# Transformer trunk: pooling, attention, gated FFN and gated embedding stages

A Trainium2 kernel in Tile, and a series of changes to it. Each change is traced through the code, then its result is given.

The kernel runs one trunk layer over 1056 tokens: pooling and attention mixers, a gated FFN and a gated embedding, with the FP32 operands of each `gemm` split into a high and a low part so that three TensorE products replace one. The FFN is built from sums of quarter blocks. A lead-in of 36 rounds (`ahead`) stores partial products to `p_d`, 22 `chunk` calls finish the gate and up products, and `down` runs seven more over spilled operands. Most weights arrive over `nc.sync` and are split on ScalarE and VectorE into the eight `wp` slots, activations share 28 `a` slots, and PSUM holds single banks first and four two-bank pairs later. Generator chains (`ffn_steps`, `alpha_steps`, `beta_steps`) emit vector work between products. The scheduler derives semaphores from the data accesses, while `keep_in_program_order` and NoSync edges fix selected orders.

## The inputs

The reference program's inputs, by name, type and shape:

~~~text
x_prompt: float32 [1, 1024, 1024]
x_sample: float32 [8, 4, 1024]
p_prompt: float32 [1, 1, 1024, 256]
p_sample: float32 [1, 8, 4, 256]
cache_k: float32 [1, 8, 128, 2, 64]
cache_v: float32 [1, 8, 128, 2, 64]
state_pool: float32 [1, 8, 15, 512]
norm_mix_pre: float32 [1, 1024]
norm_mix_post: float32 [1, 1024]
norm_ffn_pre: float32 [1, 1024]
norm_ffn_post: float32 [1, 1024]
w_in: float32 [1, 1024, 1280]
w_out: float32 [1, 1024, 1024]
attn_sinks: float32 [1, 8]
w_pool: float32 [1, 4, 128, 128]
pool_scale: float32 [1, 512]
w_gate: float32 [1, 1024, 2816]
w_up: float32 [1, 1024, 2816]
w_down: float32 [1, 2816, 1024]
w_ple: float32 [1, 256, 1024]
w_ple_gate: float32 [1, 1024, 1024]
~~~

## The kernel

This version passes the check below. Parts that the changes do not touch are left out, as marked.

~~~python
from contextlib import ExitStack
import numpy as np
import concourse.bass as bass
import concourse.tile as tile
from concourse import mybir
from concourse._compat import with_exitstack
from concourse.masks import make_identity
F32 = mybir.dt.float32
F32R = mybir.dt.float32r
AF = mybir.ActivationFunctionType
ALU = mybir.AluOpType
AX = mybir.AxisListType
NOSYNC = mybir.DependencyInfo(mybir.DependencyClass.NoSync, mybir.DependencyReason.DATA)
P = 128
D = 1024
KC = D // P
SEQ = 1024
NDEC, DSEQ = 8, 4
T = SEQ + NDEC * DSEQ
G = 3
N = T // G
NS = (N,) * G
OFF = tuple(N * g for g in range(G + 1))
NX = N
TB = 3
WIN = 128
NB = SEQ // WIN
PW = (2, 4, 8, 16)
PST = 15
FFC = 22
SLAB = 2
NSLAB = FFC // SLAB
QN = T // 4
HN = 2 * QN
PITCH = 320
PARTS = {0: ((1, 0, 0, 352),), 1: ((0, 352, 0, 176), (1, 352, 176, 176)), 2: ((0, 0, 0, 352),)}
FIRST = 14
LOOK = 4
PLE = 256
EPS = 1e-6
NEG = -1.0e30
UPRE = 16
UEXT = PST + DSEQ
ULEN = UPRE + SEQ + NDEC * UEXT
W_PAIRS = 4
W_RAW = 3
ROWS = 11
WARM = 8
A_SLOTS = 28
@with_exitstack
def trunk_kernel(
# ... lines 52 to 71 left out
    cv,
    st,
    y_o,
    kp_o,
# ... lines 76 to 81 left out
):
    nc = tc.nc
    te, ve, se, ge = nc.tensor, nc.vector, nc.scalar, nc.gpsimd
    cpool = ctx.enter_context(tc.tile_pool(name="cpool", bufs=1))
    wpool = ctx.enter_context(tc.tile_pool(name="wpool", bufs=1))
    apool = ctx.enter_context(tc.tile_pool(name="apool", bufs=1))
    spool = ctx.enter_context(tc.tile_pool(name="spool", bufs=2))
    singles = ExitStack()
    psum = [singles.enter_context(tc.tile_pool(name="psum", bufs=8, space=bass.MemoryType.PSUM))]
    dpool = ctx.enter_context(tc.tile_pool(name="dpool", bufs=1, space=bass.MemoryType.DRAM))
    cnt = [0]
    def nm(s):
        cnt[0] += 1
        return f"{s}{cnt[0]}"
    def act_tile(shape, dt=F32, s="a"):
        return apool.tile(shape, dt, tag="a", bufs=A_SLOTS, name=nm(s))
    def half(g, dt=F32, s="h"):
        return act_tile([P, 4, NS[g]], dt, s)
    pinned = [False]
    def mt(out, src):
        ins = te.transpose(out, src, ident)
        if pinned[0]:
            tc.keep_in_program_order(ins)
    def mm(*args, **kw):
        ins = te.matmul(*args, **kw)
        if pinned[0]:
            tc.keep_in_program_order(ins)
    def pair():
        return psum[0].tile([P, 2, 512], F32, tag="p", name=nm("b"))
    def bank():
        return psum[0].tile([P, 512], F32, tag="b", name=nm("b"))
    def tmp(n, s="t", dt=F32):
        return spool.tile([P, n], dt, tag="row", bufs=ROWS, name=nm(s), padded_shape=[P, HN])
    def row(s="r"):
        return tmp(HN, s).rearrange("p (i n) -> p i n", n=QN)
    def runs(dt=F32, s="f"):
        return act_tile([P, 4, PITCH], dt, s)[:, :, :QN]
    def by_chunk(a):
        return a.rearrange("p (c i) n -> p c i n", i=2)
    def const(shape, src=None, s="c", dt=F32):
        t = cpool.tile(shape, dt, name=nm(s))
        if src is not None:
            nc.scalar.dma_start(t, src)
        return t
    gn = const([P, 4, KC], gains)
    psc, skp, skd = const([P, 4]), const([P, 8]), const([P, 2])
    ident = const([P, P])
# ... lines 129 to 135 left out
    plan = []
    fixed = [False]
    kept = [False]
    def keep(ins):
        if kept[0]:
            tc.keep_in_program_order(ins)
        return ins
    def fix(ins):
        if fixed[0]:
            tc.keep_in_program_order(ins)
    def split(hi, lo, src):
        fix(se.copy(hi, src))
        fix(ve.tensor_tensor(lo, src, hi.bitcast(F32), op=ALU.subtract))
    raws, pairs = {}, {}
    in_a = set()
    queued = []
    def queue(ins):
        if queued and queued[0] is not None:
            tc.add_manual_dep(ins.ins, queued[0], NOSYNC, reason="order of loads")
        if queued:
            queued[0] = ins.ins.name
    def w_load(j):
        if j >= len(plan) or j in raws:
            return
        src, shape = plan[j]
        t = act_tile(shape) if j in in_a else wpool.tile(shape, F32, tag="wr", bufs=W_RAW, name=nm("wr"))
        queue(keep(nc.sync.dma_start(t, src)))
        raws[j] = t
    def w_tile(shape, s):
        return wpool.tile(shape, F32R, tag="wp", bufs=2 * W_PAIRS, name=nm(s))
    def w_split(j, home=None):
        if j >= len(plan) or j in pairs:
            return
        w_load(j)
        shape = plan[j][1]
        hi, lo = (home(shape, F32R) if home else w_tile(shape, s) for s in ("wh", "wl"))
        split(hi, lo, raws[j])
        pairs[j] = (hi, lo)
    def weights(j, ahead=W_PAIRS - 1):
        for i in range(j, j + ahead + 1):
            w_split(i)
            w_load(i + 1)
        return pairs[j]
    def add_plan(src, shape):
        plan.append((src, shape))
        return len(plan) - 1
    U0 = [add_plan(w_in[6 + c], [P, KC, P]) for c in range(4)]
    WK = add_plan(w_in[0], [P, KC, P])
    WV = add_plan(w_in[1], [P, KC, P])
    WQ = [add_plan(w_in[2 + c], [P, KC, P]) for c in range(4)]
    WOP = [add_plan(w_out_a[1, j], [P, 4, 256]) for j in range(2)]
    WOA, WO = [], []
# ... lines 188 to 190 left out
    ITEMS = []
    def item(kind, *js):
        ITEMS.append((kind, js))
        return len(ITEMS) - 1
    def direct_item(src, shape):
        return item("direct", add_plan(src, shape))
    def row_plan(c, i):
        return add_plan(w_gu[c, i], [P, KC, P])
    AHEAD = [(c, (0,)) for c in range(FIRST)]
    AHEAD += [(c, (1,)) for c in range(FIRST)]
    AHEAD += [(c, (0, 1)) for c in range(FIRST, FFC)]
    WA = [item("direct", row_plan(c, 0)) for c, _ in AHEAD]
    WG = []
# ... lines 204 to 207 left out
    SETS = [list(range(i, min(i + 2, NSLAB))) for i in range(0, NSLAB, 2)]
    DOWN = ("P1", "P2", "S2", "S3", "P4", "S1", "S4")
    PLAIN = {"P1": "11", "P2": "12", "P4": "22"}
    DFORM = ("S3", "S1", "S2", "S4")
    OPERAND = {"P1": "B11", "P2": "B21", "P4": "T4", "S2": "T2", "S3": "T3", "S1": "T1", "S4": "B22"}
    WDN = {}
    down_d = [dpool.tile([P, len(ps), 4, 512], F32, name=nm("dd")) for ps in SETS]
    def down_quarter(q, e):
        ps = SETS[e]
        r, c = int(q[1]) - 1, int(q[0]) - 1
        return w_dn[ps[0] : ps[0] + len(ps), c, :, r, :].rearrange("s p n -> p s n")
    for k in DOWN:
        for e, ps in enumerate(SETS):
            if k in PLAIN:
                src = down_quarter(PLAIN[k], e)
            else:
                src = down_d[e][:, :, DFORM.index(k), :]
            WDN[k, e] = direct_item(src, [P, len(ps), 512])
    PAIRS = ((5, 4), (7, 6), (1, 0), (3, 2))
    FORMS = ("S2", "S4", "S3", "S1")
    LATE = ("S4", "S1", "S2", "S3", "P4")
    gate_d = [dpool.tile([P, 4, 2, 512], F32, name=nm("gd")) for _ in range(4)]
# ... lines 230 to 241 left out
    made = {}
    until = [len(WA)]
    def plans(kind, js):
        return () if kind == "loaded" else js[:1] if kind == "half" else js
    def half_tile(j, k):
        t = w_tile([P, KC, P], "w2")
        hl = t[:, 0:4, :], t[:, 4:8, :]
        split(*hl, raws[j][:, k : k + 4, :])
        return hl
    def need(k, ahead=LOOK):
        for i in range(len(made), max(k + 1, min(k + ahead + 1, until[0]))):
            kind, js = ITEMS[i]
            if kind == "loaded":
                made[i] = w_tile([P, 2, 512], "wf")
                queue(nc.sync.dma_start(made[i].bitcast(F32), js[0]))
                continue
            for j in plans(kind, js):
                w_load(j)
            if kind == "direct":
                w_split(js[0], act_tile if i == WE[1] else None)
                made[i] = pairs[js[0]]
            else:
                made[i] = half_tile(*js)
            for kind, js in ITEMS[i + 1 : min(i + 3, until[0])]:
                for j in plans(kind, js):
                    w_load(j)
        return made[k]
    now, dve = [0.0], [0.0]
    chains = []
    share = [0.6]
    def step(ch):
        try:
            load, wait = next(ch[0])
        except StopIteration:
            chains.remove(ch)
            return
        dve[0] = max(dve[0], now[0]) + load / share[0]
        ch[1] = dve[0] + wait
    def turn(n):
        now[0] += n
        for ch in [ch for ch in chains if ch[2]] or list(chains):
            while ch in chains and ch[1] <= now[0]:
                step(ch)
    def chain(steps, wait=0, alone=False):
        chains.append([steps, now[0] + wait, alone])
    def finish(ch_list):
        for ch in ch_list:
            for _ in ch[0]:
                pass
            chains.remove(ch)
    def gemm(ps, ops, start=True, stop=True, onto=False):
        last = len(ops) - 1
        kw = dict(skip_group_check=True) if onto else {}
        start = start and not onto
        for i, (wh, wl, xh, xl) in enumerate(ops):
            mm(ps, wh, xh, start=start and i == 0, stop=False, **kw)
            mm(ps, wh, xl, start=False, stop=False, **kw)
            mm(ps, wl, xh, start=False, stop=stop and i == last, **kw)
            turn(3 * ps.shape[-1] / N)
    def ops8(w, xs):
        wh, wl = w
        return [
            (wh[:, k, :], wl[:, k, :], xs[k // 4][0][:, k % 4, :], xs[k // 4][1][:, k % 4, :])
            for k in range(KC)
        ]
    ordered = [True]
    def order(ins):
        if ordered[0]:
            tc.keep_in_program_order(ins)
    summed = []
    def rstd_steps(acc, wait=8, refine=10):
        n = acc.shape[1]
        hl = [tmp(n, "hl", F32R) for _ in range(2)]
        order(se.copy(hl[0], acc))
        order(ve.tensor_tensor(hl[1], acc, hl[0].bitcast(F32), op=ALU.subtract))
        summed.append(n)
        yield 4, wait
        if n == HN:
            ps = pair()[:, :, :QN]
            two = [ps[:, i, :] for i in range(2)]
        else:
            ps = bank()[:, :n]
            two = [ps]
        m = n // len(two)
        for i, v in enumerate(two):
            for h in range(2):
                mm(v, mean_r, hl[h][:, i * m : (i + 1) * m], start=h == 0, stop=h == 1)
        sq, low = tmp(n, "sq"), tmp(n, "lw")
        def like_ps(a):
            return a.rearrange("p (i n) -> p i n", n=m) if len(two) > 1 else a
        order(se.activation(like_ps(acc), ps, AF.Abs_reciprocal_sqrt, bias=epst))
        order(se.activation(sq, acc, AF.Square))
        order(se.activation(low, acc, AF.Identity, scale=-0.5))
        yield 0, refine
        order(ve.scalar_tensor_tensor(like_ps(sq), ps, epst, like_ps(sq), op0=ALU.add, op1=ALU.mult))
        order(ve.scalar_tensor_tensor(acc, sq, 3.0, low, op0=ALU.subtract, op1=ALU.mult))
        return acc
    def acc_tile(g):
        return tmp(NS[g], "acc")
    def sum_halves(sqs, g, pin=lambda ins: ins):
        a, b = sqs
        add = pin(ve.tensor_tensor(a, a, b, op=ALU.add))
        if g == 1:
            order(add)
        pin(ve.tensor_tensor(a[:, 0:2, :], a[:, 0:2, :], a[:, 2:4, :], op=ALU.add))
        acc = acc_tile(g)
        pin(ve.tensor_tensor(acc, a[:, 0, :], a[:, 1, :], op=ALU.add))
        return acc
    def bc4(r):
        return r.unsqueeze(1).to_broadcast([P, 4, r.shape[1]])
    def load(dst, src):
        tc.keep_in_program_order(nc.sync.dma_start(dst, src))
    tc.keep_in_program_order(se.activation(const([P, 1]), epst, AF.Abs_reciprocal_sqrt))
# ... lines 355 to 357 left out
    xr = {}
    def x_load(g, h, n=1):
        xr[g, h] = half(g, s="xr")
        for c in range(0, 4, 4 // n):
            cs = slice(c, c + 4 // n)
            k = slice(4 * h + c, 4 * h + c + 4 // n)
            load(xr[g, h][:, cs, :], x[:, k, OFF[g] : OFF[g + 1]])
    xs, acc1, r1 = [[None] * 2 for _ in range(G)], [None] * G, [None] * G
    def x_operand(g, h, behind=False):
        t = xr[g, h]
        hi, lo = half(g, F32R), half(g, F32R)
# ... lines 369 to 376 left out
    def x_squares(g):
        sqs = [xr[g, h] for h in range(2)]
        for t in sqs:
            fix(se.activation(t, t, AF.Square))
        acc1[g] = sum_halves(sqs, g)
    def u_load(c, h):
        j = U0[c]
        if h == 0:
            shape = plan[j][1]
            raws[j] = act_tile(shape) if c == 3 else wpool.tile(shape, F32, tag="wr", bufs=W_RAW, name=nm("wr"))
        load(raws[j][:, 4 * h : 4 * h + 4, :], plan[j][0][:, 4 * h : 4 * h + 4, :])
    def u_split(c, h):
        j = U0[c]
        if h == 0:
            pairs[j] = w_tile(plan[j][1], "wh"), w_tile(plan[j][1], "wl")
        split(*(t[:, 4 * h : 4 * h + 4, :] for t in pairs[j]), raws[j][:, 4 * h : 4 * h + 4, :])
# ... lines 393 to 421 left out
    wpl = wpool.tile([P, 4, P], F32, tag="wr", bufs=W_RAW, name="wpl")
    nc.sync.dma_start(wpl, w_pool)
    mixp, mixa = [None] * G, [None] * G
    def mix_tiles(g):
        return half(g, F32R, "mh"), half(g, F32R, "ml")
# ... lines 427 to 435 left out
    def toks(a, g):
        lo, hi = UPRE + OFF[g], UPRE + min(SEQ, OFF[g + 1])
        parts = [(a[:, lo:hi], slice(0, hi - lo))]
        if hi - lo < NS[g]:
            d = a[:, UPRE + SEQ : ULEN].rearrange("p (b t) -> p b t", t=UEXT)
            parts.append((d[:, :, PST:], slice(hi - lo, NS[g])))
        return parts
    def like(a, v):
        return a.rearrange("p (b t) -> p b t", t=DSEQ) if len(v.shape) == 3 else a
# ... lines 445 to 449 left out
    def u_decode(c):
        return us[c][:, UPRE + SEQ : ULEN].rearrange("p (b t) -> p b t", t=UEXT)
# ... lines 452 to 468 left out
    def u_evict(c, g):
        for v, cols in toks(us[c], g):
            ve.tensor_tensor(v, like(ups[c, g][:, cols], v), like(r1[g][:, cols], v), op=ALU.mult)
    def u_norm(steps, g):
        try:
            next(steps)
        except StopIteration as e:
            r1[g] = e.value
# ... lines 477 to 538 left out
    def u_mix(c):
        for g in range(G):
            ps = bank()
            hi, lo = mixp[g][0][:, c, :], mixp[g][1][:, c, :]
            gemm(ps[:, : NS[g]], [(wplh[:, c, :], wpll[:, c, :], hi, lo)])
            gc = psc[:, c : c + 1]
            se.activation(hi, ps[:, : NS[g]], AF.Identity, scale=gc)
            ve.scalar_tensor_tensor(lo, ps[:, : NS[g]], gc, hi.bitcast(F32), op0=ALU.mult, op1=ALU.subtract)
# ... lines 547 to 566 left out
    QS = P + DSEQ
# ... lines 568 to 606 left out
    def softmax(t, nh, scale, sk, nsk):
        mx = spool.tile([P, nh], F32, tag="mx", name=nm("mx"))
        ve.tensor_reduce(mx, t, axis=AX.X, op=ALU.max)
        nmx = spool.tile([P, nh], F32, tag="nmx", name=nm("nmx"))
        ve.scalar_tensor_tensor(nmx, mx, -scale, nsk, op0=ALU.mult, op1=ALU.min)
        es = spool.tile([P, nh], F32, tag="es", name=nm("es"))
        ve.tensor_tensor(es, sk, nmx, op=ALU.add)
        se.activation(es, es, AF.Exp)
        sm = spool.tile([P, nh], F32, tag="sm", name=nm("sm"))
# ... lines 616 to 623 left out
    def m4(i, n=4):
        return am[:, i, :].unsqueeze(1).to_broadcast([P, n, WIN])
    def v4(a):
        return a.rearrange("p (c k) -> p c k", k=WIN)
# ... lines 628 to 694 left out
    NK = WIN + NDEC * DSEQ
# ... lines 696 to 711 left out
    def dturned(t):
        pt = act_tile([P, 4, P])
        ps = bank()
        for kv in range(2):
            mt(ps[:, kv * P : (kv + 1) * P], t[:, kv, :WIN])
            mt(ps[: NDEC * DSEQ, (2 + kv) * P : (3 + kv) * P], t[:, kv, WIN:])
        two = ps.rearrange("p (k r) -> p k r", r=P)
        ve.tensor_copy(pt[:, 0:2, :], two[:, 0:2, :])
        ve.tensor_copy(pt[: NDEC * DSEQ, 2:4, :], two[: NDEC * DSEQ, 2:4, :])
        return pt
# ... lines 722 to 735 left out
    def out_pool(m, g):
        wh, wl = weights(WOP[m // 2], 1)
        cols = slice((m % 2) * P, (m % 2 + 1) * P)
        ps = bank()
        hi, lo = mixp[g]
        gemm(ps[:, : NS[g]], [(wh[:, k, cols], wl[:, k, cols], hi[:, k, :], lo[:, k, :]) for k in range(4)])
        se.copy(ys[g][0][:, m, :], ps[:, : NS[g]])
    acc = [acc_tile(g) for g in range(G)]
    def squares_into(acc_g, src, first):
        if first:
            se.activation(acc_g, src, AF.Square)
        else:
            sq = tmp(src.shape[-1], "sq")
            se.activation(sq, src, AF.Square)
            ve.tensor_tensor(acc_g, acc_g, sq, op=ALU.add)
    def out_attn(m, g):
        wh, wl = weights(WOA[g != 2][m // 2], 1)
        cols = slice((m % 2) * P, (m % 2 + 1) * P)
        ps = bank()
        hi, lo = mixa[g]
        gemm(ps[:, : NS[g]], [(wh[:, k, cols], wl[:, k, cols], hi[:, k, :], lo[:, k, :]) for k in range(4)])
        yv = ys[g][0][:, m, :]
        ve.tensor_tensor(yv, yv, ps[:, : NS[g]], op=ALU.add)
        squares_into(acc[g], yv, m == 0)
        se.activation(yv, yv, AF.Identity, scale=gn[:, 1, m : m + 1])
    def out_proj(m, g):
        w = weights(WO[g != 2][m], 0)
        ps = bank()
        if ys[g][1] is None:
            ys[g][1] = half(g, s="y")
        gemm(ps[:, : NS[g]], ops8(w, [mixa[g], mixp[g]]))
        se.activation(ys[g][1][:, m - 4, :], ps[:, : NS[g]], AF.Identity, scale=gn[:, 1, m : m + 1])
        squares_into(acc[g], ps[:, : NS[g]], False)
    fill = [(out_pool, m, g) for m in range(4) for g in (2, 0, 1)]
    fill += [(out_attn, m, 2) for m in range(4)] + [(out_proj, m, 2) for m in range(4, KC)]
    def filler(n):
        for _ in range(n):
            if fill:
                f, *at = fill.pop(0)
                f(*at)
# ... lines 776 to 809 left out
    x1d = [[dpool.tile([P, 4, HN], F32, name=nm("x1d")) for _ in range(2)] for _ in range(2)]
    raw = [[None] * 2 for _ in range(2)]
    fx, ready = {}, set()
    def ffn_steps(g):
# ... lines 814 to 823 left out
        for h in range(2):
            for b, to, lo, n in PARTS[g]:
                nc.sync.dma_start(x1d[b][h][:, :, to : to + n], x1[g][h][:, :, lo : lo + n])
            for c in range(4):
                k = 4 * h + c
                for b, to, lo, n in PARTS[g]:
                    if raw[b][h] is None:
                        raw[b][h] = [runs(s="fr") for _ in range(2)]
                    while n:
# ... lines 833 to 856 left out
    def sum_steps(to, first, second):
        (b11, b21), (b12, b22) = first, second
        def sums(out, a, b):
            for t in range(2):
                ve.tensor_tensor(out[t], a[t], b[t], op=ALU.subtract)
        def keep(key, src):
            to[key] = [[runs(F32R, "fh") for _ in range(2)] for _ in range(2)]
            for t in range(2):
                split(to[key][0][t], to[key][1][t], src[t])
# ... lines 866 to 868 left out
        yield 16, 0
        keep("B22", b22)
        yield 16, 0
        sums(b22, b22, b11)
# ... lines 873 to 875 left out
        for key, src in (("T4", b21), ("T2", b22), ("T3", b12), ("T1", b11)):
            keep(key, src)
            yield 16, 0
    def operand(key, i=None):
        while (key not in fx) if i is None else ((key, i) not in ready):
            step(chains[0])
        return fx[key]
    pinned[0] = True
    chain(ffn_steps(2), 16, alone=True)
    for m in range(4):
        for g in (1, 0):
# ... lines 887 to 889 left out
    for m in range(4, KC):
        out_proj(m, 1)
    chain(ffn_steps(1), 19, alone=True)
    for m in range(4, KC):
        out_proj(m, 0)
        need(0, m - 4)
    chain(ffn_steps(0), 19)
    share[0] = 0.6
    spilled = {}
    evens = []
    def stage(key, pair_, src):
        spilled[key, pair_] = dpool.tile([P, 2, QN], F32, name=nm("xd"))
        keep(nc.sync.dma_start(spilled[key, pair_], src))
    def chunk_put(c, h0, h1):
        def sub(out, a, b):
            keep(ve.tensor_tensor(out, a, b, op=ALU.subtract))
        pair_, slot = c // SLAB, c % SLAB
        if slot == 0:
            stage("B11", pair_, h0)
            yield
            t1 = row("t1")
            sub(t1, h1, h0)
            stage("T1", pair_, t1)
            evens[:] = t1, h1
            return
        t1, b12 = evens
        stage("B21", pair_, h0)
        stage("B22", pair_, h1)
        yield
        t2, t4 = row("t2"), row("t4")
        sub(t2, h1, t1)
        stage("T2", pair_, t2)
        sub(t4, h0, t2)
        stage("T4", pair_, t4)
        sub(b12, h1, b12)
        stage("T3", pair_, b12)
    def quarter_sums(a1, a2):
        a11, a12, a21, a22 = a1[:, 0:4, :], a1[:, 4:8, :], a2[:, 0:4, :], a2[:, 4:8, :]
        for out, a, b, op in (
            (a22, a21, a22, ALU.add),
            (a21, a11, a21, ALU.subtract),
            (a11, a22, a11, ALU.subtract),
            (a12, a12, a11, ALU.subtract),
        ):
            keep(ge.tensor_tensor(out, a, b, op=op))
    w_forms = {}
    def w_raws(c):
        if c < FFC:
            for j in WG[c]:
                w_load(j)
    def w_half(c):
        if c < FFC:
            w_forms[c] = {"P4": half_tile(WG[c][1], 4)}
    def w_split2(c, i):
        if c < FFC:
            hl = w_tile([P, KC, P], "sh"), w_tile([P, KC, P], "sl")
            split(*hl, raws[WG[c][i]])
            for h, k in enumerate((("S2", "S4"), ("S3", "S1"))[i]):
                w_forms[c][k] = quarter(hl, h)
    def ops4(w, x, i):
        at = [(k // 2, 2 * (k % 2) + i) for k in range(4)]
        return [
            (w[0][:, k, :], w[1][:, k, :], x[0][t][:, j, :], x[1][t][:, j, :]) for k, (t, j) in enumerate(at)
        ]
    def product(w, x, onto=None):
        ps = pair()[:, :, :QN] if onto is None else onto
        for i in range(2):
            gemm(ps[:, i, :], ops4(w, x, i), onto=onto is not None)
        return ps
    def add(out, a, b, op=ALU.add):
        keep(ve.tensor_tensor(out, a, b, op=op))
    def quarter(w, h):
        return tuple(t[:, 4 * h : 4 * h + 4, :] for t in w)
    p_d = [dpool.tile([P, 2, 2, QN], F32, name=nm("pd")) for _ in range(FFC)]
    second = []
    lag = [0]
    def ahead(w, c, i):
        lag[0] += 1
        while len(second) > (4 if lag[0] < 5 else 1):
            second.pop(0)()
        wg = need(w)
        ps = bank()[:, :QN]
        gemm(ps, ops4(quarter(wg, 0), operand("B11", i), i))
        st = row("st")
        se.copy(st[:, 0, :], ps)
        def rest():
            gemm(ps, ops4(quarter(wg, 1), operand("B21", i), i), onto=True)
            se.copy(st[:, 1, :], ps)
            nc.sync.dma_start(p_d[c][:, :, i, :], st)
        second.append(rest)
    parts = {}
    def part_load(c):
        if c < FFC:
            parts[c] = act_tile([P, 2, 2, QN], s="p")
            keep(nc.sync.dma_start(parts[c], p_d[c]))
    sums = []
    def sums_on(n=1):
        if not sums:
            sums.append(down_sums())
        for _ in range(n):
            next(sums[0], None)
    unput = []
    flow = {}
    def chunk(c):
        kept[0] = fixed[0] = True
        p = parts.pop(c)
        p1, c11 = p[:, 0], p[:, 1]
        w = w_forms.pop(c)
        w_raws(c + 2)
        part_load(c + 1)
        if c + 1 < FFC:
            quarter_sums(*(raws[j] for j in WG[c + 1]))
        put = iter(())
        if unput:
            last, h0, h1, c12 = unput.pop()
            keep(se.activation(c12, c12, AF.Silu))
        keep(se.activation(c11, c11, AF.Silu))
        s2 = product(w["S2"], operand("T2"))
        if c:
            add(h1, h1, c12, ALU.mult)
            put = chunk_put(last, h0, h1)
            next(put, None)
        add(p1, p1, s2)
        sums_on(2 + c % 2)
        for _ in put:
            pass
        u4 = row("u4")
        add(u4, p1, product(w["S4"], operand("B22")))
        u3 = row("u3")
        add(u3, p1, product(w["S3"], operand("T3")))
        if c == FFC - 2:
            sums_on(4 * NSLAB)
        if c == FFC - 1:
            need(WDN["P1", 0], 0)
        w_split2(c + 1, 0)
        c21 = row("c21")
        add(c21, u3, product(w["P4"], operand("T4")))
        add(c21, c21, c11, ALU.mult)
        if c == FFC - 1:
            for n in range(2):
                x_split(n)
        w_split2(c + 1, 1)
        w_half(c + 2)
        if c == FFC - 1:
            x_split(2)
        p5 = product(w["S1"], operand("T1"))
        add(u3, u3, p5)
        add(u4, u4, p5)
        unput.append((c, c21, u3, u4))
        if c == FFC - 1:
            keep(se.activation(u4, u4, AF.Silu))
            add(u3, u3, u4, ALU.mult)
            for _ in chunk_put(c, c21, u3):
                pass
        kept[0] = fixed[0] = False
    os_ = [[None] * 2 for _ in range(2)]
    x2 = [[None] * 2 for _ in range(2)]
    x2d = [[dpool.tile([P, 4, HN], F32, name=nm("x2d")) for _ in range(2)] for _ in range(2)]
    pls = [None] * 2
    acc3 = [None] * 2
    def by_row(a):
        return a.rearrange("p (i n) -> p i n", n=QN)
    def half_squares(o):
        sqs = [runs(s="sq") for _ in range(2)]
        for sq, y in zip(sqs, o):
            se.activation(sq, y, AF.Square)
        add(sqs[0], sqs[0], sqs[1])
        return sqs[0]
    def folded(b, sq):
        acc3[b] = tmp(HN, "acc")
        add(by_row(acc3[b]), sq[:, 0:2, :], sq[:, 2:4, :])
    def ple_operand(b):
        hi, lo = runs(F32R, "pl"), runs(F32R, "pl")
        for k in range(2):
            pr = row("pr")
            nc.sync.dma_start(pr, by_row(p[:, k, HN * b : HN * (b + 1)]))
            v = slice(2 * k, 2 * k + 2)
            split(hi[:, v, :], lo[:, v, :], pr)
        pls[b] = hi, lo
    def x2_load(b, h):
        x2[b][h] = [runs(s="x2") for _ in range(2)]
        for t in range(2):
            src = x1d[b][h][:, 2 * t : 2 * t + 2, :].rearrange("p c (i n) -> p (c i) n", n=QN)
            nc.sync.dma_start(x2[b][h][t], src)
    def x2_make(b, h, t, r):
        y, xt = os_[b][h][t], x2[b][h][t]
        for j in range(2):
            m = 4 * h + 2 * t + j
            v = y[:, 2 * j : 2 * j + 2, :]
            ve.scalar_tensor_tensor(v, v, gn[:, 3, m : m + 1], by_row(r), op0=ALU.mult, op1=ALU.mult)
        add(xt, xt, y)
        dst = x2d[b][h][:, 2 * t : 2 * t + 2, :].rearrange("p c (i n) -> p (c i) n", n=QN)
        nc.sync.dma_start(dst, xt)
    def operand_tiles(key):
        e7[key] = [[runs(F32R, "eh") for _ in range(2)] for _ in range(2)]
    def operand_split(key, t, src):
        split(e7[key][0][t], e7[key][1][t], src)
    def gate_sums(n):
        two = []
        for m in PAIRS[n]:
            t = act_tile([P, KC, P], s="ws")
            nc.sync.dma_start(t, w_pg[m])
            two.append(t)
        yield
        quarter_sums(*two)
        yield
        for j, t in enumerate(two):
            hl = [act_tile([P, 2, 512], F32R, "ws") for _ in range(2)]
            split(*hl, t.rearrange("p (f k) n -> p f (k n)", f=2))
            yield
            for h, v in enumerate(hl):
                nc.sync.dma_start(gate_d[n][:, 2 * j : 2 * j + 2, h, :], v.bitcast(F32))
            yield
    def down_sums():
        def slab(s):
            if s < NSLAB:
                for c in range(2):
                    t = act_tile([P, 2, 512], s="ds")
                    keep(nc.sync.dma_start(t, w_dn[s, c]))
                    held.append(t)
        held = []
        slab(0)
        for s in range(NSLAB):
            y, x = held
            del held[:]
            dst = down_d[s // 2][:, s % 2]
            for i, (out, a, b, op) in enumerate(
                (
# ... lines 1118 to 1122 left out
            ):
                keep(ge.tensor_tensor(out, a, b, op=op))
                if i == 0:
                    slab(s + 1)
                yield
                if i == 2:
                    keep(nc.sync.dma_start(dst[:, 0:2], x))
            keep(nc.sync.dma_start(dst[:, 2:4], y))
    e7 = {}
    xops = {}
    got, halved = {}, set()
    def x_get(upto):
        for n in range(len(DOWN) * NSLAB):
            if n <= upto:
                x_load(n)
                x_split(n)
    def x_load(n):
        if n not in got:
            k, c = DOWN[n // NSLAB], n % NSLAB
            got[n] = runs(F32R, "xo")
            queue(keep(nc.sync.dma_start(got[n][:, 2:4, :].bitcast(F32), spilled[OPERAND[k], c])))
    def x_split(n):
        if n not in halved:
            t = got[n]
            halved.add(n)
            split(t[:, 0:2, :], t[:, 2:4, :], t[:, 2:4, :].bitcast(F32))
            xops[n] = t
    def down(k, banks, onto=False, ends=None, order_=(0, 1, 2, 3), behind=None, far=6, groups=((0,), (1,), (2,), (3,), (4, 5))):
        n0 = DOWN.index(k) * NSLAB
        for es in groups:
            ops = []
            for e in es:
                for i, c in enumerate(SETS[e]):
                    x_get(n0 + c + far)
                wh, wl = need(WDN[k, e], 2)
                for i, c in enumerate(SETS[e]):
                    ops.append((c, wh[:, i, :], wl[:, i, :], xops.pop(n0 + c)))
            for j in order_:
                cols = slice(j * P, (j + 1) * P)
                if banks[j] is None:
                    banks[j] = pair()[:, :, :QN]
                for c, wh, wl, t in ops:
                    for q in range(2):
                        gemm(
                            banks[j][:, q, :],
                            [(wh[:, cols], wl[:, cols], t[:, q, :], t[:, 2 + q, :])],
                            c == 0,
                            c == NSLAB - 1,
                            onto=onto,
                        )
                if 5 in es:
                    ends(j, banks[j])
                if behind:
                    behind(es[0], j)
    def out_half():
        return [runs(s="o") for _ in range(2)]
    def at_j(o, j):
        return o[j // 2][:, 2 * (j % 2) : 2 * (j % 2) + 2, :]
    for n, (w, (c, qs)) in enumerate(zip(WA, AHEAD)):
        for i in qs:
            ahead(w, c, i)
        if n == len(WA) - 4:
            w_raws(0)
        if n == len(WA) - 3:
            w_half(0)
            quarter_sums(*(raws[j] for j in WG[0]))
        if n == len(WA) - 2:
            w_raws(1)
    w_split2(0, 0)
    part_load(0)
    while second:
        second.pop(0)()
    w_split2(0, 1)
    w_half(1)
    singles.close()
    psum[0] = ctx.enter_context(tc.tile_pool(name="pairs", bufs=4, space=bass.MemoryType.PSUM))
    for c in range(FFC):
        if c == FFC - 1:
            until[0] = len(ITEMS)
            w_load(plans(*ITEMS[WDN["P1", 0]])[0])
            for n in range(6):
                x_load(n)
        chunk(c)
    share[0] = 0.5
    queued[:] = [None]
    gates_at = [0]
    gates = (x for n in range(4) for x in gate_sums(n))
    def gates_on(e, j):
        gates_at[0] += j == 3
        if j == 3 and gates_at[0] > 2:
            next(gates, None)
    def squares_end(o, b):
        def end(v):
            sq = row("sq")
            se.activation(sq, v, AF.Square)
            add(by_row(acc3[b]), by_row(acc3[b]), sq)
        return end
    u = out_half()
    banks = [None] * 4
    down("P1", banks, ends=lambda j, ps: se.copy(at_j(u, j), ps), behind=gates_on)
    os_[0][0] = c11 = out_half()
    down("P2", banks, onto=True, ends=lambda j, ps: se.copy(at_j(c11, j), ps), behind=gates_on)
    folded(0, half_squares(c11))
    down("S2", [None] * 4, ends=lambda j, ps: add(at_j(u, j), at_j(u, j), ps), behind=gates_on)
    u3 = out_half()
    down("S3", [None] * 4, ends=lambda j, ps: add(at_j(u3, j), at_j(u, j), ps), behind=gates_on)
    ple_operand(0)
    os_[0][1] = c21 = out_half()
    def c21_end(j, ps):
        v = at_j(c21, j)
        add(v, at_j(u3, j), ps)
        squares_end(c21, 0)(v)
    down("P4", [None] * 4, ends=c21_end, far=4, behind=gates_on)
    for _ in gates:
        pass
    for h in range(2):
        x2_load(0, h)
    norm = rstd_steps(acc3[0])
    se.activation(tmp(1), epst, AF.Abs_reciprocal_sqrt)
    ordered[0] = True
    next(norm)
    def alpha_steps(r):
        for h in range(2):
            operand_tiles(f"B{h + 1}1")
            for t in range(2):
                x2_make(0, h, t, r)
                yield 34, 0
                operand_split(f"B{h + 1}1", t, x2[0][h][t])
                yield 16, 0
    def norm_behind(e, j):
        if e == 0 and j == 1:
            next(norm)
        if e == 0 and j == 2:
            try:
                next(norm)
            except StopIteration as x:
                ordered[0] = False
                chain(alpha_steps(x.value), 0)
    def s1_end(j, ps):
        for o in (u3, u):
            add(at_j(o, j), at_j(o, j), ps)
    down("S1", [None] * 4, ends=s1_end, behind=norm_behind, far=4, groups=((0, 1), (2,), (3,), (4, 5)))
    os_[1] = [u, u3]
    folded(1, half_squares(u3))
    def u_end(j, ps):
        if chains:
            finish(list(chains))
        v = at_j(u, j)
        add(v, v, ps)
        squares_end(u, 1)(v)
    down("S4", [None] * 4, ends=u_end, far=4)
    def embed(w, m, b):
        ph, pl = pls[b]
        wh, wl = need(w, 2)
        cols = slice((m % 4) * P, (m % 4 + 1) * P)
        pp = pair()[:, :, :QN]
        for i in range(2):
            gemm(pp[:, i, :], [(wh[:, k, cols], wl[:, k, cols], ph[:, 2 * k + i, :], pl[:, 2 * k + i, :]) for k in range(2)])
        return pp
    def x2_row(m, b):
        t = row("xm")
        nc.sync.dma_start(t, by_row(x2d[b][m // 4][:, m % 4, :]))
        return t
    WHOLE = ((slice(0, 2), slice(0, QN)),)
    PIECES = ((slice(0, 1), slice(0, QN)), (slice(1, 2), slice(0, QN // 2)), (slice(1, 2), slice(QN // 2, QN)))
    def ple_end(gate, xm, pp, m, b, pieces=WHOLE, onto=None):
        sg = row("sg")
        for at in pieces:
            at = (slice(None), *at)
            g = gate[at] if pieces is WHOLE else gate[at[1].start][:, at[2]].unsqueeze(1)
            if onto is not None:
                add(onto[at], onto[at], g)
                g = onto[at]
            se.activation(sg[at], g, AF.Sigmoid)
        for at in pieces:
            at = (slice(None), *at)
            add(sg[at], sg[at], pp[at], ALU.mult)
            add(sg[at], sg[at], xm[at])
            dst = by_row(y_o[:, m, HN * b : HN * (b + 1)])
            nc.sync.dma_start(dst[at], sg[at])
    def two_rows(s):
        t = runs(s=s)
        return t[:, 0:2, :], t[:, 2:4, :]
    def beta_steps():
        norm = rstd_steps(acc3[1])
        next(norm)
        yield
        next(norm)
        try:
            next(norm)
        except StopIteration as e:
            r = e.value
        for h in (1, 0):
            x2_load(1, h)
        x2_make(1, 1, 0, r)
        operand_tiles("B22")
        operand_split("B22", 0, x2[1][1][0])
        yield
        x2_make(1, 1, 1, r)
        operand_split("B22", 1, x2[1][1][1])
        yield
        (b11, b21), (b12, b22) = x2
        for t in range(2):
            x2_make(1, 0, t, r)
            add(b11[t], b12[t], b11[t], ALU.subtract)
            yield
        for t in range(2):
            add(b12[t], b22[t], b12[t], ALU.subtract)
        yield
        operand_tiles("T1")
        for t in range(2):
            operand_split("T1", t, b11[t])
            yield
        for t in range(2):
            add(b22[t], b22[t], b11[t], ALU.subtract)
        ple_operand(1)
        yield
        operand_tiles("T2")
        for t in range(2):
            operand_split("T2", t, b22[t])
            yield
        operand_tiles("T3")
        for t in range(2):
            operand_split("T3", t, b12[t])
        yield
        for t in range(2):
            add(b21[t], b21[t], b22[t], ALU.subtract)
        yield
        operand_tiles("T4")
        for t in range(2):
            operand_split("T4", t, b21[t])
            yield
    beta = beta_steps()
    def on(n=1):
        for _ in range(n):
            next(beta, None)
    on()
    u2 = {}
    for a, _ in PAIRS:
        ps = product(need(W1[a][0], 6), e7["B11"])
        if a in (5, 1):
            both = two_rows("p1")
        u2[a] = both[a in (7, 3)]
        se.copy(u2[a], ps)
        xm = x2_row(a, 0)
        pp = embed(WE[a // 4], a, 0)
        on()
        product(need(W1[a][1], 6), e7["B21"], ps)
        ple_end(ps, xm, pp, a, 0)
        on()
    c12, p5 = {}, {}
    for k in LATE:
        for g in range(2):
            for i in range(2):
                a, b = PAIRS[2 * g + i]
                w = need(W2[k, a], 5)
                if k != "P4":
                    w = [w[:, h].rearrange("p (k n) -> p k n", n=P) for h in range(2)]
                last = k == LATE[-1] and g == i == 1
                key = {"S4": "B22", "P4": "T4"}.get(k, "T" + k[1])
                if last:
                    ps = [pair()[:, h, :QN] for h in range(2)]
                    for h in range(2):
                        gemm(ps[h], ops4(w, e7[key], h))
                else:
                    ps = product(w, e7[key])
                if k == "S4":
                    if i == 0:
                        both = two_rows("c12")
                    c12[a] = both[i]
                    se.copy(c12[a], ps)
                elif k == "S1":
                    if i == 0:
                        both = two_rows("p5")
                    p5[a] = both[i]
                    se.copy(p5[a], ps)
                    add(c12[a], c12[a], ps)
                elif k == "S2":
# ... lines 1401 to 1409 left out
                else:
# ... lines 1411 to 1413 left out
                    else:
                        pp = embed(WE[b // 4], b, 0)
                    if g == 1 and i == 0:
                        late_pp = embed(WE[PAIRS[3][1] // 4], PAIRS[3][1], 0)
                    ple_end(ps, xm, pp, b, 0, onto=u2[a], pieces=PIECES if last else WHOLE)
                on()
    on(20)
TOKENS = np.r_[2 * N : T, N : N + N // 2, 0:N, N + N // 2 : 2 * N]
_OUTS = [
# ... lines 1423 to 1431 left out
def _layout(i):
    f = lambda a: np.asarray(a, dtype=np.float32) if not isinstance(a, np.ndarray) else a
    i = {k: f(v) for k, v in i.items()}
    tok = lambda a, s, c: np.concatenate([a.reshape(-1, c), s.reshape(-1, c)]).reshape(T, c // P, P).transpose(2, 1, 0)
# ... lines 1436 to 1450 left out
    out = {
# ... lines 1452 to 1469 left out
        "cv": i["cache_v"][0].reshape(NDEC, WIN, P).transpose(1, 0, 2),
        "st": i["state_pool"][0].reshape(NDEC, PST, 4, P).transpose(3, 2, 0, 1),
    }
    return {k: np.ascontiguousarray(v) for k, v in out.items()}
def kernel(**inputs):
    import concourse.bacc as _bacc
    from concourse.bass_utils import run_bass_kernel_spmd as _run
    nc = _bacc.Bacc("TRN2", target_bir_lowering=False, num_devices=1, dynamic_dma_scratch_size=1024)
    arrays, args = {}, []
    for name, a in _layout(inputs).items():
        arrays[f"in_{name}_dram"] = a
        args.append(nc.dram_tensor(f"in_{name}_dram", a.shape, mybir.dt.from_np(a.dtype), kind="ExternalInput").ap())
    for name, shape in _OUTS:
        args.append(nc.dram_tensor(f"out_{name}_dram", shape, F32, kind="ExternalOutput").ap())
# ... lines 1484 to 1501 left out
~~~

## The check

Each version is built for the chip and then run in the instruction-level simulator with its race detector on. The run must end, and the outputs must be finite and agree with the reference within bounds. A version can fail by a data race (a PSUM bank conflict among them), a semaphore race, a deadlock, NaN or inf, wrong values, a read of memory that it has not written, or a refusal by the build. The simulator fills memory that was never written with NaN and refuses most reads of bytes that still belong to an earlier tile. Tile gives a tile its slot at its first write; tiles of one tag take their slots in the order in which the code first writes them, while other ready work may be reordered; a deadlock over slots is found when the kernel is built.

## Change 1, to the kernel above

This one passes the check and is taken as given; some later changes start from it.

~~~diff
--- before.py
+++ after.py
@@ -106,7 +106,10 @@
         ins = te.matmul(*args, **kw)
         if pinned[0]:
             tc.keep_in_program_order(ins)
+    early = []
     def pair():
+        if early:
+            return early.pop()
         return psum[0].tile([P, 2, 512], F32, tag="p", name=nm("b"))
     def bank():
         return psum[0].tile([P, 512], F32, tag="b", name=nm("b"))
@@ -971,10 +974,10 @@
         ps = bank()[:, :QN]
         gemm(ps, ops4(quarter(wg, 0), operand("B11", i), i))
         st = row("st")
-        se.copy(st[:, 0, :], ps)
+        fix(se.copy(st[:, 0, :], ps))
         def rest():
             gemm(ps, ops4(quarter(wg, 1), operand("B21", i), i), onto=True)
-            se.copy(st[:, 1, :], ps)
+            fix(se.copy(st[:, 1, :], ps))
             nc.sync.dma_start(p_d[c][:, :, i, :], st)
         second.append(rest)
     parts = {}
@@ -1037,6 +1040,8 @@
         add(u4, u4, p5)
         unput.append((c, c21, u3, u4))
         if c == FFC - 1:
+            need(WDN["P1", 1], 0)
+            x_split(3)
             keep(se.activation(u4, u4, AF.Silu))
             add(u3, u3, u4, ALU.mult)
             for _ in chunk_put(c, c21, u3):
@@ -1174,35 +1179,53 @@
                     ends(j, banks[j])
                 if behind:
                     behind(es[0], j)
+            if es[-1] == 1:
+                kept[0] = fixed[0] = False
     def out_half():
         return [runs(s="o") for _ in range(2)]
     def at_j(o, j):
         return o[j // 2][:, 2 * (j % 2) : 2 * (j % 2) + 2, :]
     for n, (w, (c, qs)) in enumerate(zip(WA, AHEAD)):
+        left = len(WA) - n
+        if left == 5:
+            finish(list(chains))
         for i in qs:
             ahead(w, c, i)
-        if n == len(WA) - 4:
+            if left == 1 and i == 0:
+                w_split2(0, 0)
+        if left == 5:
             w_raws(0)
-        if n == len(WA) - 3:
+        if left == 4:
             w_half(0)
             quarter_sums(*(raws[j] for j in WG[0]))
-        if n == len(WA) - 2:
+        if left == 3:
             w_raws(1)
-    w_split2(0, 0)
-    part_load(0)
+            part_load(0)
+        if left == 2:
+            fixed[0] = True
+            w_half(1)
+    w_split2(0, 1)
     while second:
         second.pop(0)()
-    w_split2(0, 1)
-    w_half(1)
+    fixed[0] = False
     singles.close()
     psum[0] = ctx.enter_context(tc.tile_pool(name="pairs", bufs=4, space=bass.MemoryType.PSUM))
+    early[:] = [pair(), pair()]
     for c in range(FFC):
         if c == FFC - 1:
             until[0] = len(ITEMS)
-            w_load(plans(*ITEMS[WDN["P1", 0]])[0])
-            for n in range(6):
+            dn = [plans(*ITEMS[WDN["P1", e]])[0] for e in range(3)]
+            kept[0] = True
+            w_load(dn[0])
+            for n in range(4):
                 x_load(n)
+            w_load(dn[1])
+            for n in range(4, 6):
+                x_load(n)
+            w_load(dn[2])
+            kept[0] = False
         chunk(c)
+    kept[0] = fixed[0] = True
     share[0] = 0.5
     queued[:] = [None]
     gates_at = [0]
@@ -1235,8 +1258,6 @@
     down("P4", [None] * 4, ends=c21_end, far=4, behind=gates_on)
     for _ in gates:
         pass
-    for h in range(2):
-        x2_load(0, h)
     norm = rstd_steps(acc3[0])
     se.activation(tmp(1), epst, AF.Abs_reciprocal_sqrt)
     ordered[0] = True
@@ -1250,6 +1271,9 @@
                 operand_split(f"B{h + 1}1", t, x2[0][h][t])
                 yield 16, 0
     def norm_behind(e, j):
+        if e == 0 and j == 0:
+            for h in range(2):
+                x2_load(0, h)
         if e == 0 and j == 1:
             next(norm)
         if e == 0 and j == 2:
@@ -1306,6 +1330,7 @@
     def beta_steps():
         norm = rstd_steps(acc3[1])
         next(norm)
+        yield
         yield
         next(norm)
         try:
~~~

## Change 2, on top of change 1

~~~diff
--- before.py
+++ after.py
@@ -109,7 +109,7 @@
     early = []
     def pair():
         if early:
-            return early.pop()
+            return early.pop(0)
         return psum[0].tile([P, 2, 512], F32, tag="p", name=nm("b"))
     def bank():
         return psum[0].tile([P, 512], F32, tag="b", name=nm("b"))
@@ -1083,8 +1083,11 @@
             v = y[:, 2 * j : 2 * j + 2, :]
             ve.scalar_tensor_tensor(v, v, gn[:, 3, m : m + 1], by_row(r), op0=ALU.mult, op1=ALU.mult)
         add(xt, xt, y)
+    def x2_put(b, h, t):
         dst = x2d[b][h][:, 2 * t : 2 * t + 2, :].rearrange("p c (i n) -> p (c i) n", n=QN)
-        nc.sync.dma_start(dst, xt)
+        ins = nc.sync.dma_start(dst, x2[b][h][t])
+        if queued[0] is not None:
+            tc.add_manual_dep(ins.ins, queued[0], NOSYNC, reason="order of loads")
     def operand_tiles(key):
         e7[key] = [[runs(F32R, "eh") for _ in range(2)] for _ in range(2)]
     def operand_split(key, t, src):
@@ -1270,6 +1273,7 @@
                 yield 34, 0
                 operand_split(f"B{h + 1}1", t, x2[0][h][t])
                 yield 16, 0
+                x2_put(0, h, t)
     def norm_behind(e, j):
         if e == 0 and j == 0:
             for h in range(2):
~~~

The change makes `pair()` take `early` tiles from the front, and moves the store of `x2` into `x2d` out of `x2_make` into a new `x2_put`, ordered behind the last queued load and called in `alpha_steps`. Two things are to be checked: whether the edge from `queued[0]` can always be met without a cycle over slots, and whether every part of `x2d` that `x2_row` reads has been written.

`x2_put` puts its store behind the load named in `queued[0]`. In `alpha_steps` that is a load issued in `down("S1", ...)` or `down("S4", ...)`, and its slot comes free through products that read no `x2d` block. The `x2[0]` tiles stay held for `beta_steps` anyway, so no load waits for the store to free one. The edge closes no cycle.

The store used to sit in `x2_make`, which `alpha_steps` calls with `b` = 0 and `beta_steps` with `b` = 1. `x2_put` is new, so all its calls are in the diff: one site, `x2_put(0, h, t)`, four stores, all into `x2d[0]`. `beta_steps` still makes the rows of half 1 and then overwrites them, as in `add(b12[t], b22[t], b12[t], ALU.subtract)`.

The calls for half 1 are in lines left out, but `ple_end` must fill `y_o` columns 528 to 1055 with `b` = 1, from a row that `x2_row(m, 1)` takes out of `x2d[1]`. That block was never written, so the row is NaN, and `add(sg[at], sg[at], xm[at])` would carry it into `y_o`.

Verdict: it produces NaN or inf.

Result: the version produced NaN or inf.

~~~text
NonfiniteError: x2d517_3012 has 67584 nan elements, 100%
~~~

## Change 3, on top of change 1

~~~diff
--- before.py
+++ after.py
@@ -106,10 +106,7 @@
         ins = te.matmul(*args, **kw)
         if pinned[0]:
             tc.keep_in_program_order(ins)
-    early = []
     def pair():
-        if early:
-            return early.pop()
         return psum[0].tile([P, 2, 512], F32, tag="p", name=nm("b"))
     def bank():
         return psum[0].tile([P, 512], F32, tag="b", name=nm("b"))
@@ -1188,7 +1185,7 @@
     for n, (w, (c, qs)) in enumerate(zip(WA, AHEAD)):
         left = len(WA) - n
         if left == 5:
-            finish(list(chains))
+            fixed[0] = True
         for i in qs:
             ahead(w, c, i)
             if left == 1 and i == 0:
@@ -1202,7 +1199,6 @@
             w_raws(1)
             part_load(0)
         if left == 2:
-            fixed[0] = True
             w_half(1)
     w_split2(0, 1)
     while second:
@@ -1210,7 +1206,7 @@
     fixed[0] = False
     singles.close()
     psum[0] = ctx.enter_context(tc.tile_pool(name="pairs", bufs=4, space=bass.MemoryType.PSUM))
-    early[:] = [pair(), pair()]
+    pair()
     for c in range(FFC):
         if c == FFC - 1:
             until[0] = len(ITEMS)
@@ -1258,6 +1254,8 @@
     down("P4", [None] * 4, ends=c21_end, far=4, behind=gates_on)
     for _ in gates:
         pass
+    for h in range(2):
+        x2_load(0, h)
     norm = rstd_steps(acc3[0])
     se.activation(tmp(1), epst, AF.Abs_reciprocal_sqrt)
     ordered[0] = True
@@ -1271,9 +1269,6 @@
                 operand_split(f"B{h + 1}1", t, x2[0][h][t])
                 yield 16, 0
     def norm_behind(e, j):
-        if e == 0 and j == 0:
-            for h in range(2):
-                x2_load(0, h)
         if e == 0 and j == 1:
             next(norm)
         if e == 0 and j == 2:
@@ -1330,7 +1325,6 @@
     def beta_steps():
         norm = rstd_steps(acc3[1])
         next(norm)
-        yield
         yield
         next(norm)
         try:
~~~

The change drops `early` for one unused `pair()`, replaces `finish(list(chains))` with an earlier `fixed[0] = True`, moves `x2_load(0, h)` ahead of `rstd_steps`, and removes a `yield` from `beta_steps`. Two things are to be checked: whether chain steps still pending can run among the pinned copies without a circular wait over slots, and whether the unwritten `pair()` tile leaves all four `pairs` slots usable.

`AHEAD` has 14 + 14 + 8 = 36 entries, so `left == 5` is round 31. Its `B11` and `B21` operands were ready for both `i` in earlier rounds, so pending chain steps withhold nothing there. `fixed[0] = True` now precedes that round's `ahead` calls. The first one runs `need(w)`, which with `LOOK = 4` makes item 35. Its `fix(se.copy(hi, src))` is pinned ahead of round 31's `fix(se.copy(st[:, 0, :], ps))`.

The eight `wp` slots hold the pairs of items 31 to 34, so item 35's `hi` waits for pair 31. Pair 31 is last read by round 31's two `rest` closures. Each accumulates with `onto=True` into a bank that the `st[:, 0, :]` copy must read first. That copy stands behind item 35's copy on ScalarE, whose queue the Trainium skill (PSUM — Partial Sum Buffer) calls strict FIFO. Split waits for slot, slot for `rest`, `rest` for copy, copy for split.

The lone `pair()` is never written, so it takes none of the four `pairs` slots.

Verdict: it deadlocks.

Result: the version deadlocked.

~~~text
DeadlockException: Deadlock detected!
Tile wh703_4299 (needed by I-4301, InstTensorCopy from kernel.py::147) is waiting for a slot of tag 'wp' of pool 'wpool' (bufs=8); all of that tag's slots are held by wh674_4060, wh679_4095, wh686_4161, wh697_4235, wl675_4061, wl680_4096, wl687_4162, wl698_4236.
If the tiles on a line above must be live at the same time, raise bufs= for their tag or give some of them another tag.
  line 1503, in kernel: with tile.TileContext(nc) as tc:
~~~

## Change 4, on top of change 1

~~~diff
--- before.py
+++ after.py
@@ -1258,6 +1258,8 @@
     down("P4", [None] * 4, ends=c21_end, far=4, behind=gates_on)
     for _ in gates:
         pass
+    for h in range(2):
+        x2_load(0, h)
     norm = rstd_steps(acc3[0])
     se.activation(tmp(1), epst, AF.Abs_reciprocal_sqrt)
     ordered[0] = True
@@ -1271,9 +1273,6 @@
                 operand_split(f"B{h + 1}1", t, x2[0][h][t])
                 yield 16, 0
     def norm_behind(e, j):
-        if e == 0 and j == 0:
-            for h in range(2):
-                x2_load(0, h)
         if e == 0 and j == 1:
             next(norm)
         if e == 0 and j == 2:
@@ -1330,7 +1329,6 @@
     def beta_steps():
         norm = rstd_steps(acc3[1])
         next(norm)
-        yield
         yield
         next(norm)
         try:
~~~

The change moves the two `x2_load(0, h)` calls from `norm_behind` to just before `rstd_steps(acc3[0])`, and removes one of the two adjacent `yield` lines in `beta_steps`. Two things are to be checked: whether the `x2[0]` tiles get "a" slots there without waiting on work ordered behind them, and whether the `rstd_steps(acc3[1])` matmuls, now emitted one step earlier, can have their `hl` operands in time.

When `down("P4", ...)` ends, the tiles of tag `a` that later phases still read are `u`, `c11`, `u3` and `c21` (8), the two of `ple_operand(0)` and the four S1 slabs fetched by `far=4`: 14 of 28. P4's own slabs and the `ws` tiles of `gate_sums` have their last readers emitted above the moved loop. Four `x2[0]` tiles make 18, so they wait only for earlier work. The loads are bare `nc.sync.dma_start` calls, neither kept nor queued, and `alpha_steps`, their reader, starts later, in `norm_behind`.

With one `yield` gone, the second `next(norm)` falls in the first `on()` of the `PAIRS` loop, after `embed` and before the `B21` product. `hl` comes from `acc3[1]`, completed by the `u_end` calls, which need S4 and earlier products, all ahead of it on TensorE. The tracked read-after-write makes the matmul wait, which costs time alone. Its `pair()` is the third live one beside `ps` and `pp`, of four, and the reads emitted in the same step free it.

Verdict: it passes the check.

Result: the version passed the check.

## Change 5, on top of change 4

~~~diff
--- before.py
+++ after.py
@@ -109,7 +109,7 @@
     early = []
     def pair():
         if early:
-            return early.pop()
+            return early.pop(0)
         return psum[0].tile([P, 2, 512], F32, tag="p", name=nm("b"))
     def bank():
         return psum[0].tile([P, 512], F32, tag="b", name=nm("b"))
@@ -1083,8 +1083,11 @@
             v = y[:, 2 * j : 2 * j + 2, :]
             ve.scalar_tensor_tensor(v, v, gn[:, 3, m : m + 1], by_row(r), op0=ALU.mult, op1=ALU.mult)
         add(xt, xt, y)
+    def x2_put(b, h, t):
         dst = x2d[b][h][:, 2 * t : 2 * t + 2, :].rearrange("p c (i n) -> p (c i) n", n=QN)
-        nc.sync.dma_start(dst, xt)
+        ins = nc.sync.dma_start(dst, x2[b][h][t])
+        if queued[0] is not None:
+            tc.add_manual_dep(ins.ins, queued[0], NOSYNC, reason="order of loads")
     def operand_tiles(key):
         e7[key] = [[runs(F32R, "eh") for _ in range(2)] for _ in range(2)]
     def operand_split(key, t, src):
@@ -1338,15 +1341,18 @@
         for h in (1, 0):
             x2_load(1, h)
         x2_make(1, 1, 0, r)
+        x2_put(1, 1, 0)
         operand_tiles("B22")
         operand_split("B22", 0, x2[1][1][0])
         yield
         x2_make(1, 1, 1, r)
+        x2_put(1, 1, 1)
         operand_split("B22", 1, x2[1][1][1])
         yield
         (b11, b21), (b12, b22) = x2
         for t in range(2):
             x2_make(1, 0, t, r)
+            x2_put(1, 0, t)
             add(b11[t], b12[t], b11[t], ALU.subtract)
             yield
         for t in range(2):
~~~

The change makes `pair()` take `early` tiles from the front and moves the `x2d` store from `x2_make` into `x2_put`, ordered behind the last queued load and called for `x2[1]` in `beta_steps`. Two things are to be checked: whether every `x2d` block that `x2_row` reads is stored from its `x2` tile before that tile is overwritten, and whether the `queued[0]` edges close no cycle over slots.

`beta_steps` calls `x2_put` for all four tiles of `x2[1]`. Each call directly follows its `x2_make`, ahead of the `add` lines that overwrite `b12[t]` and `b22[t]`, so both `x2d[1]` blocks are stored in time. The store has left `x2_make`, however, and `alpha_steps` gains no call. `x2_put` is new, so its calls are exactly the three added lines, all with `b` = 1.

The first entry of `PAIRS` is (5, 4), so the loop runs `xm = x2_row(a, 0)` with `a` = 5. That reads `x2d[0][1][:, 1, :]`, a row of 128 by 528 values, and nothing has stored to that block. The simulator fills such DRAM with NaN. `ple_end` would add `xm` into `sg` and store it to `y_o`.

The `queued[0]` edges tie these stores to loads emitted earlier, whose slots come free through products of `down` and `embed` and products over `B11` and `B21`. Those products read no `x2d[1]` block, so no cycle over slots forms.

Verdict: it produces NaN or inf.

Result: the version produced NaN or inf.

~~~text
NonfiniteError: x2d515_3010 has 67584 nan elements, 100%
~~~

## Change 6, on top of change 4

~~~diff
--- before.py
+++ after.py
@@ -106,10 +106,7 @@
         ins = te.matmul(*args, **kw)
         if pinned[0]:
             tc.keep_in_program_order(ins)
-    early = []
     def pair():
-        if early:
-            return early.pop()
         return psum[0].tile([P, 2, 512], F32, tag="p", name=nm("b"))
     def bank():
         return psum[0].tile([P, 512], F32, tag="b", name=nm("b"))
@@ -1202,7 +1199,6 @@
             w_raws(1)
             part_load(0)
         if left == 2:
-            fixed[0] = True
             w_half(1)
     w_split2(0, 1)
     while second:
@@ -1210,7 +1206,7 @@
     fixed[0] = False
     singles.close()
     psum[0] = ctx.enter_context(tc.tile_pool(name="pairs", bufs=4, space=bass.MemoryType.PSUM))
-    early[:] = [pair(), pair()]
+    pair()
     for c in range(FFC):
         if c == FFC - 1:
             until[0] = len(ITEMS)
~~~

The change removes `early` in favour of one unused `pair()` call and no longer sets `fixed[0]` in the last two rounds of the lead-in, so the copies and splits there are not held in program order. Two things are to be checked: whether the unwritten `pair()` tile withholds no `pairs` slot, and whether the unpinned `w_half(1)`, `w_split2` and `st` copies can be scheduled without a circular wait over slots.

The bare `pair()` makes a tile that nothing writes. A slot is given at the first write, so it holds none of the four `pairs` slots. The `early` tiles only served the first two `product` calls, which now make their own, so the written tiles keep their number and order. In `chunk` each product's reading `add` is emitted before the next product.

After item 35, the lead-in writes six more `wp` tiles: one each in `w_half(0)` and `w_half(1)`, two in each `w_split2`. With eight slots they take over the pairs of items 32, 33 and 34. The last `rest` closures on those pairs are popped in rounds 33, 34 and 35, ahead of `w_half(1)`, `w_split2(0, 0)` and `w_split2(0, 1)` in turn. Each `rest` needs its `st[:, 0, :]` copy, and an unpinned copy stands behind no split. Loads and the order of first writes in each tag are unchanged. The diff takes orders away and adds none, so no new wait arises.

Verdict: it passes the check.

Result: the version passed the check.

## Change 7, on top of change 4

~~~diff
--- before.py
+++ after.py
@@ -106,10 +106,7 @@
         ins = te.matmul(*args, **kw)
         if pinned[0]:
             tc.keep_in_program_order(ins)
-    early = []
     def pair():
-        if early:
-            return early.pop()
         return psum[0].tile([P, 2, 512], F32, tag="p", name=nm("b"))
     def bank():
         return psum[0].tile([P, 512], F32, tag="b", name=nm("b"))
@@ -974,11 +971,11 @@
         ps = bank()[:, :QN]
         gemm(ps, ops4(quarter(wg, 0), operand("B11", i), i))
         st = row("st")
-        fix(se.copy(st[:, 0, :], ps))
+        keep(se.copy(st[:, 0, :], ps))
         def rest():
             gemm(ps, ops4(quarter(wg, 1), operand("B21", i), i), onto=True)
-            fix(se.copy(st[:, 1, :], ps))
-            nc.sync.dma_start(p_d[c][:, :, i, :], st)
+            keep(se.copy(st[:, 1, :], ps))
+            keep(nc.sync.dma_start(p_d[c][:, :, i, :], st))
         second.append(rest)
     parts = {}
     def part_load(c):
@@ -1187,30 +1184,28 @@
         return o[j // 2][:, 2 * (j % 2) : 2 * (j % 2) + 2, :]
     for n, (w, (c, qs)) in enumerate(zip(WA, AHEAD)):
         left = len(WA) - n
-        if left == 5:
-            finish(list(chains))
+        if left == 6:
+            kept[0] = fixed[0] = True
+            w_raws(0)
         for i in qs:
             ahead(w, c, i)
             if left == 1 and i == 0:
                 w_split2(0, 0)
         if left == 5:
-            w_raws(0)
-        if left == 4:
             w_half(0)
             quarter_sums(*(raws[j] for j in WG[0]))
         if left == 3:
             w_raws(1)
             part_load(0)
         if left == 2:
-            fixed[0] = True
             w_half(1)
     w_split2(0, 1)
     while second:
         second.pop(0)()
-    fixed[0] = False
+    kept[0] = fixed[0] = False
     singles.close()
     psum[0] = ctx.enter_context(tc.tile_pool(name="pairs", bufs=4, space=bass.MemoryType.PSUM))
-    early[:] = [pair(), pair()]
+    pair()
     for c in range(FFC):
         if c == FFC - 1:
             until[0] = len(ITEMS)
~~~

The change removes `early` and `finish(list(chains))`, sets `kept[0]` and `fixed[0]` six rounds before the lead-in ends, issues `w_raws(0)` and `quarter_sums` earlier, and pins the `st` copies and `p_d` stores. Two things are to be checked: whether the pinned `nc.sync` loads never wait for a slot freed only by work ordered behind them, and whether unfinished `chains` supply each operand before its pinned reader.

`left == 6` is round 30 of 36. The kept loads of `w_raws(0)` are first read by `w_half(0)`, at `left == 5`. Item 34's raw was loaded in round 28, before the pins, so what follows needs none of the pinned loads. `B11` and `B21` were ready for both `i` in earlier rounds, so unfinished chains withhold nothing from round 30 either.

What decides is the split of item 34. Round 30's first `ahead` runs `need(w)`, and `LOOK = 4` makes that item with `fixed[0]` already set. Its `fix(se.copy(hi, src))` is pinned on ScalarE ahead of `keep(se.copy(st[:, 0, :], ps))` of the same round. All eight `wp` slots belong to items 30 to 33, so `hi` waits for pair 30.

Pair 30 is released only after round 30's two `rest` closures. Each accumulates with `onto=True` into a bank that the `st[:, 0, :]` copy has to read first, and that copy is held behind the waiting split. The circle is closed.

Verdict: it deadlocks.

Result: the version deadlocked.

~~~text
DeadlockException: Deadlock detected!
Tile wh699_4239 (needed by I-4241, InstTensorCopy from kernel.py::147) is waiting for a slot of tag 'wp' of pool 'wpool' (bufs=8); all of that tag's slots are held by wh669_4016, wh674_4060, wh679_4095, wh686_4161, wl670_4017, wl675_4061, wl680_4096, wl687_4162.
If the tiles on a line above must be live at the same time, raise bufs= for their tag or give some of them another tag.
  line 1502, in kernel: with tile.TileContext(nc) as tc:
~~~

## Change 8, on top of change 4

~~~diff
--- before.py
+++ after.py
@@ -106,10 +106,7 @@
         ins = te.matmul(*args, **kw)
         if pinned[0]:
             tc.keep_in_program_order(ins)
-    early = []
     def pair():
-        if early:
-            return early.pop()
         return psum[0].tile([P, 2, 512], F32, tag="p", name=nm("b"))
     def bank():
         return psum[0].tile([P, 512], F32, tag="b", name=nm("b"))
@@ -1189,6 +1186,7 @@
         left = len(WA) - n
         if left == 5:
             finish(list(chains))
+            fixed[0] = True
         for i in qs:
             ahead(w, c, i)
             if left == 1 and i == 0:
@@ -1202,7 +1200,6 @@
             w_raws(1)
             part_load(0)
         if left == 2:
-            fixed[0] = True
             w_half(1)
     w_split2(0, 1)
     while second:
@@ -1210,7 +1207,7 @@
     fixed[0] = False
     singles.close()
     psum[0] = ctx.enter_context(tc.tile_pool(name="pairs", bufs=4, space=bass.MemoryType.PSUM))
-    early[:] = [pair(), pair()]
+    pair()
     for c in range(FFC):
         if c == FFC - 1:
             until[0] = len(ITEMS)
~~~

The change replaces the two `early` pairs with one unused `pair()` call and sets `fixed[0]` right after `finish(list(chains))`, three rounds sooner, so more of the lead-in's copies and splits keep program order. Two things are to be checked: whether that pinned order of `split` and `st` copies lets every "wp" and "row" slot come free, and whether the unwritten `pair()` tile withholds no `pairs` slot.

In round 31 of 36, `finish(list(chains))` emits the remaining operand splits unpinned, and `fixed[0] = True` follows before the `ahead` calls. The first runs `need(w)`, whose `LOOK = 4` makes item 35. Its `fix(se.copy(hi, src))` is thus pinned ahead of round 31's `fix(se.copy(st[:, 0, :], ps))`, both on ScalarE. Items 31 to 34 hold the eight `wp` slots, so item 35 waits for pair 31. That pair is last read by round 31's `rest` closures, which accumulate with `onto=True` into banks that the `st[:, 0, :]` copies must read first. Those copies stand behind item 35's copy: a circle.

The circle also keeps tag `a` stalled. `B11`, `B21`, `B22`, `T4`, `T2`, `T3` and `T1` take four tiles each, 28 in all, while a raw source is still live. The last operand split therefore waits for `B11` or `B21`, which products up to round 35 read.

The 11 `row` slots are not what runs short, and the unwritten `pair()` takes no `pairs` slot.

Verdict: it deadlocks.

Result: the version deadlocked.

~~~text
DeadlockException: Deadlock detected!
Tile fh718_4314 (needed by I-4318, InstTensorTensor from kernel.py::148) is waiting for a slot of tag 'a' of pool 'apool' (bufs=28); all of that tag's slots are held by fh480_2945, fh481_2946, fh482_2947, fh483_2948, fh484_2971, fh485_2972, fh486_2973, fh487_2974, fh693_4216, fh694_4217, fh695_4218, fh696_4219, fh703_4287, fh704_4288, fh705_4289, fh706_4290, fh707_4295, fh708_4296, fh709_4297, fh710_4298, fh711_4303, fh712_4304, fh713_4305, fh714_4306, fh715_4311, fh716_4312, fh717_4313, fr456_2809.
Tile wh719_4333 (needed by I-4335, InstTensorCopy from kernel.py::147) is waiting for a slot of tag 'wp' of pool 'wpool' (bufs=8); all of that tag's slots are held by wh674_4060, wh679_4095, wh686_4161, wh697_4235, wl675_4061, wl680_4096, wl687_4162, wl698_4236.
[cut]
~~~
